# Retimed vector-work model, mid-way mean computation and LayerNorm tail in the second mixer's schedule

A Trainium2 kernel in Tile, reviewed for correctness before it was run.

## The reference

~~~python
import math
import jax, jax.numpy as jnp
from jax import lax
import numpy as np
D_MODEL = 2048
BATCH = 1
SEQ = 256
DEPTH = 2
N_MIXERS = 2
ATT_GROUPS = ((128, 1), (512, 4), (2048, 16))
N_GROUPS = len(ATT_GROUPS)
HEAD_DIM = 128
HEADS_PER_GROUP = D_MODEL // HEAD_DIM
ATT_WIDTH = HEADS_PER_GROUP * HEAD_DIM
A_IN_COLS = 3 * N_GROUPS * ATT_WIDTH + ATT_WIDTH
BLOCK = 128
N_BUCKETS = 32
MAX_DISTANCE = 2048
CONV_WIDTH = 31
CONV_CH = D_MODEL
B_IN_COLS = 3 * CONV_CH
EPS = 1e-6
N_A = (DEPTH + 1) // 2
N_B = DEPTH // 2
kernel_name = "hybrid_dilated_attn_conformer_conv"
def _rmsnorm(x, g):
    xf = x.astype(jnp.float32)
    y = xf * lax.rsqrt(jnp.mean(xf * xf, axis=-1, keepdims=True) + EPS) * g.astype(jnp.float32)
    return y.astype(x.dtype)
def _head_rms(t, g):
    tf = t.astype(jnp.float32)
    return tf * lax.rsqrt(jnp.mean(tf * tf, axis=-1, keepdims=True) + EPS) * g.astype(jnp.float32)
def _t5_bucket(dist):
    max_exact = N_BUCKETS // 2
    is_small = dist < max_exact
    ratio = jnp.log(jnp.maximum(dist, 1).astype(jnp.float32) / max_exact) / math.log(MAX_DISTANCE / max_exact)
    large = max_exact + (ratio * (N_BUCKETS - max_exact)).astype(jnp.int32)
    large = jnp.minimum(large, N_BUCKETS - 1)
    return jnp.where(is_small, dist, large)
def _dilated_window_attention(q, k, v, bias_table, window, dilation):
    B, S, H, Dh = q.shape
    steps = window // dilation
    L = S // dilation
    Lp = -(-L // BLOCK) * BLOCK
    nb = Lp // BLOCK
    def gather(t):
        t = t.reshape(B, L, dilation, H, Dh).transpose(0, 2, 1, 3, 4).reshape(B * dilation, L, H, Dh)
        t = jnp.pad(t, ((0, 0), (0, Lp - L), (0, 0), (0, 0)))
        return t.reshape(B * dilation, nb, BLOCK, H, Dh)
    def with_prev(t):
        prev = jnp.pad(t[:, :-1], ((0, 0), (1, 0), (0, 0), (0, 0), (0, 0)))
        return jnp.concatenate([prev, t], axis=2)
    qb = gather(q)
    kk = with_prev(gather(k))
    vv = with_prev(gather(v))
    s = jnp.einsum('bnqhd,bnkhd->bnhqk', qb, kk) * (Dh ** -0.5)
    qi = jnp.arange(BLOCK)[:, None] + BLOCK
    kj = jnp.arange(2 * BLOCK)[None, :]
    step = qi - kj
    in_window = (step >= 0) & (step <= steps)
    bucket = _t5_bucket(jnp.maximum(step, 0) * dilation)
    bias = bias_table.astype(jnp.float32)[bucket].transpose(2, 0, 1)
    blk_ok = (jnp.arange(nb)[:, None, None] > 0) | (kj[None] >= BLOCK)
    mask = in_window[None] & blk_ok
    s = jnp.where(mask[None, :, None], s + bias[None, None], -jnp.inf)
    m = jnp.max(s, axis=-1, keepdims=True)
    p = jnp.exp(s - m)
    l = jnp.sum(p, axis=-1, keepdims=True)
    o = jnp.einsum('bnhqk,bnkhd->bnqhd', p / l, vv)
    lse = (m + jnp.log(l))[..., 0].transpose(0, 1, 3, 2)
    o = o.reshape(B * dilation, Lp, H, Dh)[:, :L]
    o = o.reshape(B, dilation, L, H, Dh).transpose(0, 2, 1, 3, 4).reshape(B, S, H, Dh)
    lse = lse.reshape(B * dilation, Lp, H)[:, :L]
    lse = lse.reshape(B, dilation, L, H).transpose(0, 2, 1, 3).reshape(B, S, H)
    return o, lse
def _mixer_a(h, w_in, q_gain, k_gain, w_out, rel_bias):
    B, S, _ = h.shape
    proj = h @ w_in
    qkv = proj[..., :3 * N_GROUPS * ATT_WIDTH].reshape(B, S, N_GROUPS, 3, HEADS_PER_GROUP, HEAD_DIM)
    z = proj[..., 3 * N_GROUPS * ATT_WIDTH:]
    outs, lses = [], []
    for g, (window, dilation) in enumerate(ATT_GROUPS):
        q = _head_rms(qkv[:, :, g, 0], q_gain[g])
        k = _head_rms(qkv[:, :, g, 1], k_gain[g])
        v = qkv[:, :, g, 2].astype(jnp.float32)
        table = rel_bias[:, g * HEADS_PER_GROUP:(g + 1) * HEADS_PER_GROUP]
        o, lse = _dilated_window_attention(q, k, v, table, window, dilation)
        outs.append(o)
        lses.append(lse)
    w = jax.nn.softmax(jnp.stack(lses, axis=0), axis=0)
    o = jnp.sum(w[..., None] * jnp.stack(outs, axis=0), axis=0)
    y = o.reshape(B, S, ATT_WIDTH) * jax.nn.silu(z.astype(jnp.float32))
    return y.astype(h.dtype) @ w_out
def _mixer_b(h, w_in, b_in, conv_w, conv_b, ln_g, ln_b, w_out, b_out):
    proj = h @ w_in + b_in
    a, ga, z = jnp.split(proj, 3, axis=-1)
    u = a * jax.nn.sigmoid(ga)
    u = lax.conv_general_dilated(
        u, conv_w[:, None, :].astype(u.dtype), window_strides=(1,),
        padding=((CONV_WIDTH - 1, 0),), dimension_numbers=('NWC', 'WIO', 'NWC'),
        feature_group_count=CONV_CH) + conv_b
    uf = u.astype(jnp.float32)
    mu = jnp.mean(uf, axis=-1, keepdims=True)
    var = jnp.mean(jnp.square(uf - mu), axis=-1, keepdims=True)
    uf = (uf - mu) * lax.rsqrt(var + EPS) * ln_g.astype(jnp.float32) + ln_b.astype(jnp.float32)
    y = jax.nn.silu(uf) * jax.nn.silu(z.astype(jnp.float32))
    return y.astype(h.dtype) @ w_out + b_out
def setup_inputs(seed: int = 0) -> dict:
    key = jax.random.key(seed)
    ks = jax.random.split(key, 16)
    f32 = jnp.float32
    nrm = lambda k, shape, scale: jax.random.normal(k, shape, f32) * scale
    return {
        "x": nrm(ks[0], (BATCH, SEQ, D_MODEL), 1.0),
        "norm_g": 1.0 + nrm(ks[1], (DEPTH, D_MODEL), 0.02),
        "rel_bias": nrm(ks[2], (N_BUCKETS, N_GROUPS * HEADS_PER_GROUP), 0.3),
        "a_w_in": nrm(ks[3], (N_A, D_MODEL, A_IN_COLS), D_MODEL ** -0.5),
        "a_q_gain": 1.0 + nrm(ks[4], (N_A, N_GROUPS, HEAD_DIM), 0.02),
        "a_k_gain": 1.0 + nrm(ks[5], (N_A, N_GROUPS, HEAD_DIM), 0.02),
        "a_w_out": nrm(ks[6], (N_A, ATT_WIDTH, D_MODEL), ATT_WIDTH ** -0.5),
        "b_w_in": nrm(ks[7], (N_B, D_MODEL, B_IN_COLS), D_MODEL ** -0.5),
        "b_b_in": nrm(ks[8], (N_B, B_IN_COLS), 0.02),
        "b_conv_w": nrm(ks[9], (N_B, CONV_WIDTH, CONV_CH), CONV_WIDTH ** -0.5),
        "b_conv_b": nrm(ks[10], (N_B, CONV_CH), 0.02),
        "b_ln_g": 1.0 + nrm(ks[11], (N_B, CONV_CH), 0.02),
        "b_ln_b": nrm(ks[12], (N_B, CONV_CH), 0.02),
        "b_w_out": nrm(ks[13], (N_B, CONV_CH, D_MODEL), CONV_CH ** -0.5),
        "b_b_out": nrm(ks[14], (N_B, D_MODEL), 0.02),
    }
def reference(x, norm_g, rel_bias, a_w_in, a_q_gain, a_k_gain, a_w_out,
              b_w_in, b_b_in, b_conv_w, b_conv_b, b_ln_g, b_ln_b, b_w_out, b_b_out):
    for i in range(DEPTH):
        h = _rmsnorm(x, norm_g[i])
        j = i // N_MIXERS
        if i % N_MIXERS == 0:
            x = x + _mixer_a(h, a_w_in[j], a_q_gain[j], a_k_gain[j], a_w_out[j], rel_bias)
        else:
            x = x + _mixer_b(h, b_w_in[j], b_b_in[j], b_conv_w[j], b_conv_b[j],
                             b_ln_g[j], b_ln_b[j], b_w_out[j], b_b_out[j])
    return x
_drawn_inputs = setup_inputs
def setup_inputs(seed=0):
    import zlib
    import numpy as np
    out = dict(_drawn_inputs(seed))
    spreads = {}
    factors = {'norm_g': 4.993,
     'a_q_gain': 8.0,
     'a_k_gain': 8.0,
     'b_b_in': 5.621,
     'b_conv_b': 11.226,
     'b_ln_g': 28.649,
     'b_ln_b': 28.76,
     'b_b_out': 23.864}
    for name, (base, spread) in spreads.items():
        noise = np.random.default_rng([zlib.crc32(name.encode()), seed]).standard_normal(out[name].shape)
        drawn = base * np.exp(spread * noise) if base else spread * noise
        out[name] = __import__('jax').numpy.asarray(drawn.astype(out[name].dtype))
    for name, factor in factors.items():
        out[name] = (out[name] * factor).astype(out[name].dtype)
    return out
~~~

## The kernel before

This version passed the check below.

~~~python
import math
from contextlib import ExitStack
import numpy as np
import concourse.bass as bass
import concourse.tile as tile
from concourse import mybir
from concourse.masks import make_identity
from concourse._compat import with_exitstack
F32 = mybir.dt.float32
F32R = mybir.dt.float32r
AF = mybir.ActivationFunctionType
ALU = mybir.AluOpType
AX = mybir.AxisListType
P = 128
D = 2048
S = 256
KT = D // P
NH = 16
NG = 3
DILATION = (1, 4, 16)
WINDOW = (128, 512, 2048)
NSET = 8
CG = 5
TAPS = 31
EPS = 1e-6
NEG = -1.0e30
N_BUCKETS = 32
MAX_DISTANCE = 2048
V_G0, V_G1, V_QG, V_KG, V_BIN = 0, 16, 32, 35, 38
V_CB, V_LG, V_LB, V_BO, V_CW = 86, 102, 118, 134, 150
V_N = V_CW + KT * TAPS
V_HEAD = V_BIN
@with_exitstack
def hybrid_kernel(ctx: ExitStack, tc: tile.TileContext, x_perm, x_tok, x_nat, vecs, rel, onehot, maskrow,
                  w_in, w_out, v_in, v_out, b_out, out):
    nc = tc.nc
    cpool = ctx.enter_context(tc.tile_pool(name="cpool", bufs=1))
    wpool = ctx.enter_context(tc.tile_pool(name="wpool", bufs=5))
    bpool = ctx.enter_context(tc.tile_pool(name="bpool", bufs=1))
    dram = ctx.enter_context(tc.tile_pool(name="dram", bufs=1, space=bass.MemoryType.DRAM))
    psum = ctx.enter_context(tc.tile_pool(name="psum", bufs=1, space=bass.MemoryType.PSUM))
    ctx.enter_context(tc.manual_schedule())
    def bank(tag, name, bufs):
        return psum.tile([P, 512], F32, tag=tag, name=name, bufs=bufs)
    turns = {"acc": 0, "t": 0}
    ring = [0, 1, 2, 3]
    def acc_tile(name):
        turns["acc"] += 1
        return bank(f"acc{ring[turns['acc'] % len(ring)]}", name, 1)
    def t_tile(name, i=None):
        if i is None:
            turns["t"] += 1
            i = turns["t"] % 2
        return bank(f"t{i}", name, 1)
    N_A = NSET * CG * 8
    N_WO = N_A + 2 * KT
    N_VI = N_WO + 6 * KT
    N_ALL = N_VI + 2 * KT
    LEAD = 3
    steps = {}
    def at(n, fn, *args):
        steps.setdefault(n, []).append((fn, args))
    NGLU = 8
    NB = 12
    def source(n):
        if n < N_A:
            return w_in[n]
        if n < N_WO:
            return w_out[n - N_A]
        if n < N_VI:
            return v_in[n - N_WO]
        return v_out[n - N_VI]
    def low_engine(n):
        if n < N_WO + 12:
            return nc.gpsimd if N_A + 3 <= n < N_A + 16 else nc.vector
        if n < N_VI - 3:
            return nc.gpsimd
        return nc.vector if n % 3 == 1 else nc.gpsimd
    staged = {}
    def new_chunk(n):
        raw = wpool.tile([P, 1024], F32, tag="raw", name=f"raw{n}")
        hi = wpool.tile([P, 1024], F32R, tag="hi", name=f"hi{n}")
        lo = wpool.tile([P, 1024], F32R, tag="lo", name=f"lo{n}")
        staged[n] = hi, lo
        return raw, hi, lo
    def stage(n):
        raw, hi, lo = new_chunk(n)
        if n < 8:
            xr = load_x(n)
        nc.sync.dma_start(raw, source(n))
        if n < LEAD:
            split_halves(n, raw, hi, lo, xr)
            return
        nc.scalar.copy(hi, raw)
        if n < 8:
            split_x(n, xr)
        low_engine(n).tensor_tensor(lo, raw, hi.bitcast(F32), op=ALU.subtract)
    def split_halves(n, raw, hi, lo, xr):
        for i in range(2):
            sl = slice(i * 512, (i + 1) * 512)
            nc.scalar.copy(hi[:, sl], raw[:, sl])
            x_split(2 * n + i, xr[:, i, :])
            nc.vector.tensor_tensor(lo[:, sl], raw[:, sl], hi[:, sl].bitcast(F32), op=ALU.subtract)
    vec = cpool.tile([P, V_N], F32, name="vec")
    ident = cpool.tile([P, P], F32, name="ident")
    ones = cpool.tile([P, 1], F32, name="ones")
    nhalf = cpool.tile([P, 4], F32, name="nhalf")
    nc.gpsimd.memset(ones, 1.0)
    nc.gpsimd.memset(nhalf, -0.5)
    def rsqrt_mean(dst, src, count, n):
        nc.gpsimd.tensor_scalar(dst, src, 1.0 / count, EPS, op0=ALU.mult, op1=ALU.add)
        nc.gpsimd.tensor_tensor(dst, dst, nhalf[:, :n], op=ALU.pow)
    xh = bpool.tile([P, KT, S], F32R, tag="xh", name="xh")
    xl = bpool.tile([P, KT, S], F32R, tag="xl", name="xl")
    mixed = {}
    def open_mixed():
        mixed["h"] = bpool.tile([P, NH, S], F32R, tag="yh", name="yh")
        mixed["l"] = bpool.tile([P, NH, S], F32R, tag="yl", name="yl")
    ph1 = ExitStack()
    apool = ph1.enter_context(tc.tile_pool(name="apool", bufs=1))
    r0 = cpool.tile([P, 2], F32, name="r0")
    r0h = cpool.tile([P, 2], F32, name="r0h")
    gqk = cpool.tile([P, NG], F32, name="gqk")
    ssx = cpool.tile([P, 2, 2], F32, name="ssx")
    def x_split(k, xr):
        g0 = vec[:, V_G0 + k:V_G0 + k + 1]
        if k == 0:
            nc.vector.tensor_scalar(xh[:, k, :], xr, g0, None, op0=ALU.mult)
        else:
            nc.scalar.activation(xh[:, k, :], xr, AF.Copy, scale=g0)
        nc.vector.scalar_tensor_tensor(xl[:, k, :], xr, g0, xh[:, k, :].bitcast(F32), op0=ALU.mult, op1=ALU.subtract)
    def load_first():
        xr = apool.tile([P, 2, S], F32, tag="sc", name="xr0", bufs=2)
        nc.gpsimd.dma_start(vec[:, :V_HEAD], vecs[:, :V_HEAD])
        raw, hi, lo = new_chunk(0)
        for i in range(2):
            sl = slice(i * 512, (i + 1) * 512)
            nc.sync.dma_start(raw[:, sl], source(0)[:, sl])
            nc.scalar.dma_start(xr[:, i:i + 1], x_perm[:, i:i + 1, :])
        warm_up()
        split_halves(0, raw, hi, lo, xr)
    def load_x(c):
        xr = apool.tile([P, 2, S], F32, tag=("sc", "pr")[c % 2], name=f"xr{c}", bufs=2)
        nc.sync.dma_start(xr, x_perm[:, c * 2:(c + 1) * 2, :])
        return xr
    def split_x(c, xr):
        for i in range(2):
            x_split(c * 2 + i, xr[:, i, :])
    def load_tokens(i):
        if i == 0:
            mixed["x"] = bpool.tile([P, 4, D // 2], F32, tag="yh", name="x_tok")
        nc.sync.dma_start(mixed["x"][:, i, :], x_tok[i])
    def token_squares(i):
        xt = mixed["x"][:, i, :]
        nc.scalar.activation(xt, xt, AF.Square, accum_out=ssx[:, i % 2, i // 2:i // 2 + 1])
    def warm_up():
        ps = t_tile("ps_warm")
        for i in range(20):
            nc.tensor.transpose(ps[:, (i % 4) * P:(i % 4 + 1) * P], ident, ident)
        e = cpool.tile([P, 4], F32, name="e_warm")
        nc.scalar.activation(e, nhalf, AF.Exp)
    def token_sums(ps, c0, src):
        for b in range(2):
            nc.tensor.matmul(ps[:, c0 + b:c0 + b + 1], lhsT=src[:, b * P:(b + 1) * P], rhs=ones, start=True, stop=True)
    for i in range(4):
        at(4 + i, load_tokens, i)
        at(7 + i, token_squares, i)
    def first_norm():
        mixed.clear()
        st = cpool.tile([P, 2], F32, name="st_r0")
        nc.vector.tensor_tensor(st, ssx[:, :, 0], ssx[:, :, 1], op=ALU.add)
        rsqrt_mean(r0, st, D, 2)
        nc.gpsimd.tensor_scalar(r0h, r0, 0.5, 0.0, op0=ALU.mult, op1=ALU.add)
        nc.vector.scalar_tensor_tensor(gqk, vec[:, V_QG:V_QG + NG], P ** -0.5, vec[:, V_KG:V_KG + NG],
                                       op0=ALU.mult, op1=ALU.mult)
        nc.sync.dma_start(vec[:, V_HEAD:], vecs[:, V_HEAD:])
    btab = dram.tile([NH, 4096], F32, name="btab")
    brow = {}
    def bias_load(part):
        if part == 0:
            brow["rb"] = apool.tile([N_BUCKETS, NG * NH], F32, name="rb")
            nc.sync.dma_start(brow["rb"], rel)
            brow["oh"] = bpool.tile([N_BUCKETS, 4096], F32, tag="yl", name="oh")
            nc.sync.dma_start(brow["oh"], onehot)
        else:
            brow["row"] = bpool.tile([NH, 4096], F32, tag="yh", name="row")
            nc.sync.dma_start(brow["row"], bass.AP(tensor=maskrow.tensor, offset=maskrow.offset, ap=[[0, NH], [1, 4096]]))
    def bias_split(f):
        if f == 0:
            brow["hi"] = apool.tile([N_BUCKETS, NG * NH], F32R, name="rb_hi")
            brow["lo"] = apool.tile([N_BUCKETS, NG * NH], F32R, name="rb_lo")
            nc.scalar.copy(brow["hi"], brow["rb"])
            nc.vector.tensor_tensor(brow["lo"], brow["rb"], brow["hi"].bitcast(F32), op=ALU.subtract)
        brow["oh_r"] = apool.tile([N_BUCKETS, 1024], F32R, tag="pp", name=f"oh_r{f}", bufs=1)
        nc.scalar.copy(brow["oh_r"], brow["oh"][:, f * 1024:(f + 1) * 1024])
    def bias_rows(f, half):
        ps = t_tile(f"ps_b{f}_{half}")
        for g, c0, c1 in (((0, 0, 512),), ((1, 0, 256), (2, 256, 512)))[half]:
            for i, part in enumerate(("hi", "lo")):
                nc.tensor.matmul(ps[:NH, c0:c1], lhsT=brow[part][:, g * NH:(g + 1) * NH],
                                 rhs=brow["oh_r"][:, half * 512 + c0:half * 512 + c1], start=i == 0, stop=i == 1)
        row = brow["row"][:, f * 1024 + half * 512:f * 1024 + (half + 1) * 512]
        nc.vector.tensor_tensor(row, ps[:NH, :], row, op=ALU.add)
    def bias_store(f):
        sl = slice(f * 1024, (f + 1) * 1024)
        nc.scalar.dma_start(btab[:, sl], brow["row"][:, sl])
    for i in range(2):
        at(11 + i, bias_load, i)
    for f, e in enumerate((17, 21, 23, 25)):
        at(e - 1, bias_split, f)
        at(e, bias_rows, f, 0)
        at(e + 1, bias_rows, f, 1)
        at(e + 2, bias_store, f)
    biases = {}
    def load_bias(head):
        bt = apool.tile([P, 2, 512], F32, tag="bt", name=f"bt{head}", bufs=2)
        base = btab[:, :]
        for f in range(4):
            src = bass.AP(tensor=base.tensor, offset=base.offset + head * 4096 + f * 1024,
                          ap=[[1, 64], [128, 8], [1, 64]])
            p0 = (f % 2) * 64
            nc.sync.dma_start(bt[p0:p0 + 64, f // 2, :].rearrange("p (s i) -> p s i", s=8), src)
        biases[head] = bt
    acc_a = {}
    def project(n):
        hi, lo = staged.pop(n)
        cg, kc = divmod(n, 8)
        if kc == 0:
            acc_a[cg] = [acc_tile(f"acc{cg}_{b}") for b in range(2)]
        acc = acc_a[cg]
        order = [(b, p) for b in range(2) for p in range(3)]
        if n < 8:
            order.sort(key=lambda x: x[1])
        for i in range(2):
            k = kc * 2 + i
            wh, wl = hi[:, i * 512:(i + 1) * 512], lo[:, i * 512:(i + 1) * 512]
            for b, p in order:
                sl = slice(b * P, (b + 1) * P)
                nc.tensor.matmul(acc[b], lhsT=(xl if p == 1 else xh)[:, k, sl], rhs=wl if p == 2 else wh,
                                 start=k == 0 and p == 0, stop=k == KT - 1 and p == 2)
    class Set:
        pass
    sets = [Set() for _ in range(NSET)]
    for hs in range(NSET):
        sets[hs].qk, sets[hs].qn, sets[hs].rq, sets[hs].pq, sets[hs].pp = {}, {}, {}, {}, {}
        sets[hs].pz, sets[hs].gz = {}, {}
        sets[hs].hs = hs
    def qk_sums(hs, g):
        acc = acc_a[hs * CG + g]
        for b in range(2):
            n = f"{hs}_{g}_{b}"
            sq = apool.tile([P, 4, P], F32, tag="sq", name=f"sq{n}", bufs=2)
            nc.scalar.activation(sq, acc[b].rearrange("p (c d) -> p c d", c=4), AF.Square, scale=r0[:, b:b + 1])
            ss = apool.tile([P, 4], F32, tag="ss", name=f"ss{n}", bufs=2)
            nc.vector.tensor_reduce(ss, sq, op=ALU.add, axis=AX.X)
            rq = apool.tile([P, 4], F32, tag="rq", name=f"rq{n}", bufs=2)
            rsqrt_mean(rq, ss, P, 4)
            nc.gpsimd.tensor_scalar(rq, rq, r0[:, b:b + 1], 0.0, op0=ALU.mult, op1=ALU.add)
            sets[hs].rq[g, b] = rq
    def qk_norm(hs, g):
        acc = acc_a.pop(hs * CG + g)
        for b in range(2):
            qn = apool.tile([P, 4, P], F32, tag="qn", name=f"qn{hs}_{g}_{b}", bufs=2)
            nc.vector.tensor_tensor(qn, acc[b].rearrange("p (c d) -> p c d", c=4),
                                    sets[hs].rq[g, b][:, :, None].to_broadcast([P, 4, P]), op=ALU.mult)
            sets[hs].qn[g, b] = qn
    def qk_turn(hs, g, b):
        ps = t_tile(f"psq{hs}_{g}_{b}").rearrange("p (c d) -> p c d", c=4)
        qn = sets[hs].qn.pop((g, b))
        for c in range(4):
            nc.tensor.transpose(ps[:, c, :], qn[:, c, :], ident)
        sets[hs].pq[g, b] = ps
    def qk_split(hs, g, b):
        if b == 0:
            sets[hs].qk[g] = apool.tile([P, 4, 2, S], F32R, tag="qk", name=f"qk{hs}_{g}", bufs=3)
        qk = sets[hs].qk[g]
        ps = sets[hs].pq.pop((g, b))
        sl = slice(b * P, (b + 1) * P)
        qh, ql, kh, kl = qk[:, 0:2, 0, sl], qk[:, 0:2, 1, sl], qk[:, 2:4, 0, sl], qk[:, 2:4, 1, sl]
        nc.scalar.copy(qh, ps[:, 0:2])
        nc.scalar.activation(kh, ps[:, 2:4], AF.Copy, scale=gqk[:, g:g + 1])
        nc.vector.tensor_tensor(ql, ps[:, 0:2], qh.bitcast(F32), op=ALU.subtract)
        nc.vector.scalar_tensor_tensor(kl, ps[:, 2:4], gqk[:, g:g + 1], kh.bitcast(F32), op0=ALU.mult, op1=ALU.subtract)
    def v_split(hs, part, width):
        acc = acc_a[hs * CG + 3 + part]
        out_ = []
        for b in range(2):
            vh = apool.tile([P, width], F32R, tag=f"vh{part}", name=f"vh{hs}_{part}_{b}", bufs=2)
            vl = apool.tile([P, width], F32R, tag=f"vl{part}", name=f"vl{hs}_{part}_{b}", bufs=2)
            nc.scalar.activation(vh, acc[b][:, :width], AF.Copy, scale=r0[:, b:b + 1])
            nc.vector.scalar_tensor_tensor(vl, acc[b][:, :width], r0[:, b:b + 1], vh.bitcast(F32),
                                           op0=ALU.mult, op1=ALU.subtract)
            out_.append((vh, vl))
        if part == 0:
            sets[hs].v01 = out_
        else:
            sets[hs].v2 = out_
    def z_take(hs):
        acc = acc_a.pop(hs * CG + 4)
        sets[hs].zs = []
        for b in range(2):
            zs = apool.tile([P, S], F32, tag="zs", name=f"zs{hs}_{b}", bufs=2)
            nc.scalar.activation(zs, acc[b][:, 256:512], AF.Copy, scale=r0h[:, b:b + 1])
            sets[hs].zs.append(zs)
    def z_gate(hs, b):
        zs = sets[hs].zs[b]
        e = apool.tile([P, S], F32, tag="e", name=f"e{hs}_{b}", bufs=2)
        nc.scalar.activation(e, zs, AF.Tanh)
        nc.vector.scalar_tensor_tensor(zs, e, 1.0, zs, op0=ALU.add, op1=ALU.mult)
    class Unit:
        pass
    def scores(u):
        sl = slice(u.b * P, (u.b + 1) * P)
        u.ps = bank("s", f"s{u.n}", 1)
        u.py = t_tile(f"sy{u.n}").rearrange("p (g c k) -> p g c k", g=2, c=2)
        q, k = u.set.qk[0][:, u.h], u.set.qk[0][:, 2 + u.h]
        for n, (i, j) in enumerate(((0, 0), (0, 1), (1, 0))):
            nc.tensor.matmul(u.ps[:, :S], lhsT=q[:, i, sl], rhs=k[:, j, :], start=n == 0, stop=n == 2)
        for g in range(2):
            q, k = u.set.qk[1 + g][:, u.h], u.set.qk[1 + g][:, 2 + u.h]
            nc.tensor.matmul(u.py[:, g], lhsT=q[:, 0, sl], rhs=k[:, :, sl], start=True, stop=False, skip_group_check=True)
            nc.tensor.matmul(u.py[:, g, 0, :], lhsT=q[:, 1, sl], rhs=k[:, 0, sl], start=False, stop=True,
                             skip_group_check=True)
    def softmax(u):
        sc = apool.tile([P, 512], F32, tag="sc", name=f"sc{u.n}", bufs=2)
        u.m = apool.tile([P, 4], F32, tag="m", name=f"m{u.n}", bufs=4)
        bias = biases[u.head][:, u.b, :].rearrange("p (s i) -> p s i", s=8)[:, :, ::-1]
        s8 = sc.rearrange("p (s i) -> p s i", s=8)
        s4 = sc[:, S:].rearrange("p (g k) -> p g k", g=2)
        nc.vector.tensor_tensor(s8[:, 0:4], u.ps[:, :S].rearrange("p (s i) -> p s i", s=4), bias[:, 0:4], op=ALU.add)
        nc.vector.tensor_tensor(s8[:, 4:8].rearrange("p (g s) i -> p g s i", g=2),
                                u.py[:, :, 0, :].rearrange("p g (s i) -> p g s i", s=2),
                                bias[:, 4:8].rearrange("p (g s) i -> p g s i", g=2), op=ALU.add)
        nc.vector.tensor_tensor(s4, s4, u.py[:, :, 1, :], op=ALU.add)
        nc.vector.tensor_reduce(u.m[:, 1:2], sc, op=ALU.max, axis=AX.X, negate=True)
        u.pr = apool.tile([P, 4, P], F32, tag="pr", name=f"pr{u.n}", bufs=2)
        nc.scalar.activation(u.pr.rearrange("p a b -> p (a b)"), sc, AF.Exp, bias=u.m[:, 1:2], accum_out=u.m[:, 2:3])
    def weigh(u):
        nc.vector.reciprocal(u.m[:, 3:4], u.m[:, 2:3])
        zs = u.set.zs[u.b][:, u.h * P:(u.h + 1) * P]
        nc.vector.tensor_scalar(zs, zs, u.m[:, 3:4], None, op0=ALU.mult)
    def turn(u):
        u.pt = t_tile(f"pt{u.n}").rearrange("p (c q) -> p c q", c=4)
        for c in range(4):
            nc.tensor.transpose(u.pt[:, c, :], u.pr[:, c, :], ident)
    def split(u):
        if u.b == 0:
            u.set.pp[u.h] = apool.tile([P, 4, 4, P], F32R, tag="pp", name=f"pp{u.n}", bufs=1)
        pp = u.set.pp[u.h]
        hi, lo = pp[:, :, 1 + u.b, :], pp[:, :, 3 * u.b, :]
        nc.scalar.copy(hi, u.pt)
        nc.vector.tensor_tensor(lo, u.pt, hi.bitcast(F32), op=ALU.subtract)
    def values(st, h):
        pp, v01, v2 = st.pp.pop(h), st.v01, st.v2
        st.po = bank("o", f"o{st.hs}_{h}", 1)
        po = st.po
        cs = slice(h * P, (h + 1) * P)
        for i in range(2):
            vh, vl = v01[i]
            nc.tensor.matmul(po, lhsT=vh[:, cs], rhs=pp[:, i, :, :], start=i == 0, stop=False, skip_group_check=True)
            nc.tensor.matmul(po[:, P:3 * P], lhsT=vl[:, cs], rhs=pp[:, i, 1:3, :], start=False, stop=False,
                             skip_group_check=True)
        for b in range(2):
            q0 = (1 + b) * P
            for i, ((vh, vl), col) in enumerate(((v01[b], 2 + h), (v2[b], h))):
                cs = slice(col * P, (col + 1) * P)
                nc.tensor.matmul(po[:, 2 * b * P:2 * (b + 1) * P], lhsT=vh[:, cs], rhs=pp[:, 2 + i, 2 * b:2 * b + 2, :],
                                 start=False, stop=False, skip_group_check=True)
                nc.tensor.matmul(po[:, q0:q0 + P], lhsT=vl[:, cs], rhs=pp[:, 2 + i, 1 + b, :],
                                 start=False, stop=i == 1, skip_group_check=True)
    def gated(st, h):
        po = st.po.rearrange("p (c q) -> p c q", c=4)
        xs = apool.tile([P, 2, P], F32, tag="xs", name=f"xs{st.hs}_{h}", bufs=1)
        st.y = apool.tile([P, 2, P], F32, tag="y", name=f"y{st.hs}_{h}", bufs=2)
        nc.scalar.copy(xs, po[:, 0:4:3, :])
        nc.vector.tensor_tensor(st.y, po[:, 1:3, :], xs, op=ALU.add)
        nc.vector.tensor_tensor(st.y, st.y, st.gz.pop(h), op=ALU.mult)
    def y_split(st, h):
        head = 2 * st.hs + h
        src = st.y.rearrange("p b (f i) -> p (b f) i", f=2)
        if not mixed:
            open_mixed()
        hi = mixed["h"][:, head, :].rearrange("p (i f) -> p f i", f=4)
        lo = mixed["l"][:, head, :].rearrange("p (i f) -> p f i", f=4)
        nc.scalar.copy(hi, src)
        nc.vector.tensor_tensor(lo, src, hi.bitcast(F32), op=ALU.subtract)
    def z_turn(st, h):
        st.pz[h] = t_tile(f"pz{st.hs}_{h}")
        for b in range(2):
            nc.tensor.transpose(st.pz[h][:, b * P:(b + 1) * P], st.zs[b][:, h * P:(h + 1) * P], ident)
    def z_put(st, h):
        st.gz[h] = apool.tile([P, 2, P], F32, tag="gz", name=f"gz{st.hs}_{h}", bufs=2)
        nc.scalar.copy(st.gz[h].rearrange("p b q -> p (b q)"), st.pz.pop(h)[:, :2 * P])
    for hs in range(NSET):
        n0 = hs * CG * 8
        last = hs == NSET - 1
        for h in range(2):
            at(n0 + 34 + 2 * h, load_bias, 2 * hs + h)
        for g in range(NG):
            e = n0 + g * 8 + 7
            if e == 7:
                at(e + 4, first_norm)
                e += 4
            at(e + 1, qk_sums, hs, g)
            at(e + 3, qk_norm, hs, g)
            late = 2 * (hs > 0 and g == 0)
            at(e + late + 4, qk_turn, hs, g, 0)
            at(e + late + 5, qk_split, hs, g, 0)
            at(e + 3 * late // 2 + 5, qk_turn, hs, g, 1)
            at(e + 3 * late // 2 + 6, qk_split, hs, g, 1)
        at(n0 + 32, v_split, hs, 0, 512)
        e = n0 + 39
        at(e + 1 - last, v_split, hs, 1, 256)
        at(e + 1 - last, z_take, hs)
        at(e + 2 + last, z_gate, hs, 0)
        at(e + 3 + 2 * last, z_gate, hs, 1)
        for i in range(4):
            u = Unit()
            u.set, u.h, u.b, u.head, u.n = sets[hs], i // 2, i % 2, 2 * hs + i // 2, f"{hs}_{i}"
            t = e + 1 + 2 * i if last else e + 3 + 3 * i
            for dt, fn in ((0, scores), (1, softmax), (2, weigh), (3, turn), (4, split)):
                at(t + dt, fn, u)
            if u.b == 1:
                at(t + 5, values, sets[hs], u.h)
                if last and u.h == 0:
                    t += 2
                at(t + 4, z_turn, sets[hs], u.h)
                at(t + 5, z_put, sets[hs], u.h)
                at(t + 6 - (last and u.h == 0), gated, sets[hs], u.h)
                at(t + 7 - (last and u.h == 0), y_split, sets[hs], u.h)
    oacc = {}
    def three(acc, xh_, xl_, wh, wl, first, last):
        nc.tensor.matmul(acc, lhsT=xh_, rhs=wh, start=first, stop=False)
        nc.tensor.matmul(acc, lhsT=xl_, rhs=wh, start=False, stop=False)
        nc.tensor.matmul(acc, lhsT=xh_, rhs=wl, start=False, stop=last)
    def pair(accs, hi, lo, kc, mh, ml, blocks_first):
        order = [(i, b) for i in range(2) for b in range(2)]
        if blocks_first:
            order.sort(key=lambda x: x[1])
        for i, b in order:
            k, cs, ts = 2 * kc + i, slice(i * 512, (i + 1) * 512), slice(b * P, (b + 1) * P)
            three(accs[b], mh[:, k, ts], ml[:, k, ts], hi[:, cs], lo[:, cs], k == 0, k == KT - 1)
    def project_out(n, n0, mh, ml, tag):
        hi, lo = staged.pop(n)
        m = n - n0
        if m < KT:
            if m == 0:
                for cg in range(2):
                    oacc[cg] = [acc_tile(f"{tag}{cg}_{b}") for b in range(2)]
            for cg in range(2):
                cs = slice(cg * 512, (cg + 1) * 512)
                for b in range(2):
                    ts = slice(b * P, (b + 1) * P)
                    three(oacc[cg][b], mh[:, m, ts], ml[:, m, ts], hi[:, cs], lo[:, cs], m == 0, m == KT - 1)
            return
        cg, kc = divmod(m, 8)
        if kc == 0:
            oacc[cg] = [acc_tile(f"{tag}{cg}_{b}") for b in range(2)]
        pair(oacc[cg], hi, lo, kc, mh, ml, kc == 7)
    f = Set()
    def load_residual():
        f.x1 = bpool.tile([P, 2, D], F32, tag="xh", name="x1")
        for q in range(4):
            sl = slice(q * 512, (q + 1) * 512)
            at(N_A + 1 + 2 * q, nc.sync.dma_start, f.x1[:, :, sl], x_nat[:, :, sl])
    def open_second():
        ph1.close()
        f.pool = ctx.enter_context(tc.tile_pool(name="fpool", bufs=1))
        f.hh = f.pool.tile([P, KT, S], F32R, name="hh")
        f.hl = f.pool.tile([P, KT, S], F32R, name="hl")
        f.bo = f.pool.tile([P, 2 * D], F32, tag="gate", name="bo")
        f.d = bpool.tile([P, KT, S], F32, tag="xl", name="d")
        f.ss1 = f.pool.tile([P, 2, 4], F32, name="ss1")
        f.mu = f.pool.tile([P, S], F32, name="mu")
        f.sb = f.pool.tile([P, 512], F32, name="sb")
    def residual(cg):
        for b in range(2):
            xs = f.x1[:, b, cg * 512:(cg + 1) * 512]
            nc.vector.tensor_tensor(xs, oacc[cg][b], xs, op=ALU.add)
        oacc.pop(cg)
    def square_sum(cg):
        for b in range(2):
            sq = f.pool.tile([P, 512], F32, tag="ev", name=f"sq1_{cg}_{b}", bufs=4)
            nc.scalar.activation(sq, f.x1[:, b, cg * 512:(cg + 1) * 512], AF.Square, accum_out=f.ss1[:, b, cg:cg + 1])
    def x_turn(q):
        f.pt[q] = t_tile(f"px{q}").rearrange("p (c t) -> p c t", c=2)
        for c in range(2):
            for b in range(2):
                ct = 2 * q + c
                nc.tensor.transpose(f.pt[q][:, c, b * P:(b + 1) * P], f.x1[:, b, ct * P:(ct + 1) * P], ident)
    def h_split(q):
        ps = f.pt.pop(q)
        for c in range(2):
            ct = 2 * q + c
            g1 = vec[:, V_G1 + ct:V_G1 + ct + 1]
            nc.scalar.activation(f.hh[:, ct, :], ps[:, c], AF.Copy, scale=g1)
            nc.vector.scalar_tensor_tensor(f.hl[:, ct, :], ps[:, c], g1, f.hh[:, ct, :].bitcast(F32),
                                           op0=ALU.mult, op1=ALU.subtract)
    f.pt = {}
    at(N_A, load_residual)
    at(N_A + 14, open_second)
    for cg, e in enumerate((N_A + 15, N_A + 15, N_A + 23, N_A + 31)):
        at(e, residual, cg)
        e += 2 * (cg == 1)
        at(e + 1, square_sum, cg)
        for i in range(2):
            at(e + 1 + i, x_turn, 2 * cg + i)
            at(e + 2 + i, h_split, 2 * cg + i)
    def spread(ps, c0, col):
        for b in range(2):
            nc.tensor.matmul(ps[:, c0 + b * P:c0 + (b + 1) * P], lhsT=col[:, b:b + 1].to_broadcast([P, P]), rhs=ident,
                             start=True, stop=True)
    def r1_sums():
        st = f.pool.tile([P, 2], F32, name="st_r1")
        nc.vector.tensor_reduce(st, f.ss1, op=ALU.add, axis=AX.X)
        f.r1 = f.pool.tile([P, 2], F32, name="r1")
        rsqrt_mean(f.r1, st, D, 2)
    def bias_fetch():
        nc.sync.dma_start(f.bo[:, :D], bass.AP(tensor=b_out.tensor, offset=b_out.offset, ap=[[0, P], [1, D]]))
    def bias_add(b):
        nc.vector.tensor_tensor(f.x1[:, b, :], f.x1[:, b, :], f.bo[:, :D], op=ALU.add)
        if b == 1:
            f.gate = f.pool.tile([P, KT, S], F32, tag="gate", name="gate")
    at(N_WO + 1, r1_sums)
    at(N_WO - 4, bias_fetch)
    at(N_WO + 4, bias_add, 0)
    at(N_WO + 6, bias_add, 1)
    acc_b, ev_b, ps_g = {}, {}, {}
    def project_b(n):
        hi, lo = staged.pop(n)
        g, kc = divmod(n - N_WO, 8)
        if kc == 0:
            if g == 0:
                ring[:] = [i for i in ring if i != 3]
                open_convolution()
            acc_b[g] = [acc_tile(f"b{g}_{b}") for b in range(2)]
        pair(acc_b[g], hi, lo, kc, f.hh, f.hl, kc in (0, 7))
    def open_convolution():
        f.sums = bank("acc3", "sums", 1)
        f.chains = [bank("s", "c0", 1), bank("o", "c1", 1)]
        f.u = []
        for i in range(2):
            u = bpool.tile([P, 8, TAPS - 1 + S], F32, tag=("yh", "yl")[i], name=f"u{i}")
            nc.gpsimd.memset(u[:, :, :TAPS - 1], 0.0)
            f.u += [u[:, j, :] for j in range(8)]
    def take_group(g):
        accs = acc_b.pop(g)
        ev_b[g] = []
        for b in range(2):
            ev = f.pool.tile([P, 512], F32, tag="ev", name=f"ev{g}_{b}", bufs=4)
            nc.scalar.activation(ev, accs[b], AF.Copy, scale=f.r1[:, b:b + 1])
            ev_b[g].append(ev)
    def turn_group(g, part, t):
        ps = ps_g[g, part] = t_tile(f"pg{g}_{part}", t).rearrange("p (c t) -> p c t", c=2)
        for c in range(2):
            for b in range(2):
                ct = 2 * part + c
                nc.tensor.transpose(ps[:, c, b * P:(b + 1) * P], ev_b[g][b][:, ct * P:(ct + 1) * P], ident)
    line = []
    HALF_J = 6
    CHUNK = 2.72
    clock = [0.0]
    def busy(us):
        clock[0] += us
    def run_line(now):
        clock[0] = max(clock[0], now)
        while line and clock[0] < now + CHUNK:
            cost, fn, args = line.pop(0)[1:]
            fn(*args)
            busy(cost)
    def glu(g):
        pa, pg = ps_g.pop((g, 0)), ps_g.pop((g, 1))
        ev_b.pop(g)
        for c in range(2):
            j = 2 * g + c
            tg = f.pool.tile([P, S], F32, tag="tg", name=f"tg{j}", bufs=2)
            nc.scalar.activation(tg, pg[:, c], AF.Sigmoid, bias=vec[:, V_BIN + 16 + j:V_BIN + 17 + j])
            nc.vector.scalar_tensor_tensor(f.u[j][:, TAPS - 1:], pa[:, c], vec[:, V_BIN + j:V_BIN + j + 1], tg,
                                           op0=ALU.add, op1=ALU.mult)
            busy(0.4)
            at(f.n + 1, conv_line, j, f.u[j])
    def conv_line(j, u):
        c = []
        cw = V_CW + j * TAPS
        before = [i for i, x in enumerate(line) if x[0] == ("merge", j - 2)]
        first = (("first", j), 0.0, conv_first, (j, u, cw, c))
        if before:
            line.insert(before[0] + 1, first)
        else:
            conv_first(j, u, cw, c)
        for t in range(2, TAPS):
            line.append((("tap", j), 0.41, conv_tap, (u, cw, c, t)))
        line.append((("merge", j), 0.7, conv_merge, (j, c)))
    def conv_first(j, u, cw, c):
        c += [ps[:, j % 2 * S:(j % 2 + 1) * S] for ps in f.chains]
        nc.scalar.activation(c[0], u[:, 0:S], AF.Identity, scale=vec[:, cw:cw + 1], bias=vec[:, V_CB + j:V_CB + j + 1])
        nc.scalar.activation(c[1], u[:, 1:1 + S], AF.Copy, scale=vec[:, cw + 1:cw + 2])
    def conv_tap(u, cw, c, t):
        nc.vector.scalar_tensor_tensor(c[t % 2], u[:, t:t + S], vec[:, cw + t:cw + t + 1], c[t % 2],
                                       op0=ALU.mult, op1=ALU.add)
    def conv_merge(j, c):
        half = f.pool.tile([P, S], F32, tag="half", name=f"half{j}", bufs=2)
        if j <= HALF_J:
            nc.scalar.copy(half, c[1])
        else:
            nc.vector.tensor_tensor(half, c[1], f.mu, op=ALU.subtract)
        nc.vector.tensor_tensor(f.d[:, j, :], c[0], half, op=ALU.add)
        if j == 0:
            nc.scalar.copy(f.sums[:, S:], f.d[:, 0, :])
        elif j < HALF_J:
            nc.vector.tensor_tensor(f.sums[:, S:], f.sums[:, S:], f.d[:, j, :], op=ALU.add)
            busy(0.36)
            if j == HALF_J - 1:
                nc.scalar.copy(f.sb[:, :S], f.sums[:, S:])
                at(f.n + 2, mid_sums)
                at(f.n + 4, mid_spread)
        elif j == HALF_J:
            nc.vector.tensor_tensor(f.d[:, :j + 1, :], f.d[:, :j + 1, :], f.mu[:, None, :].to_broadcast([P, j + 1, S]),
                                    op=ALU.subtract)
            busy(2.2)
            for i in (0, j, *range(1, j)):
                squares(i)
        else:
            squares(j)
    def mid_sums():
        token_sums(f.sums, 0, f.sb[:, :S])
        f.mc = f.pool.tile([P, 2], F32, name="mc")
        nc.vector.tensor_scalar(f.mc, f.sums[:, :2], 1.0 / (HALF_J * P), None, op0=ALU.mult)
    def mid_spread():
        spread(f.sums, 0, f.mc)
        nc.scalar.copy(f.mu, f.sums[:, :S])
    def squares(j):
        d = f.d[:, j, :]
        if j == 0:
            nc.scalar.activation(f.sums[:, :S], d, AF.Square)
            return
        sq = f.pool.tile([P, S], F32, tag="sq1", name=f"lsq{j}", bufs=8)
        nc.scalar.activation(sq, d, AF.Square)
        if j == HALF_J:
            nc.scalar.copy(f.sums[:, S:], d)
        before = [i for i, x in enumerate(line) if x[0][0] == "sum"]
        place = before[-1] + 2 if before else 3
        line.insert(min(place, len(line)), (("sum", j), 0.75 if j > HALF_J else 0.4, gather, (j, sq)))
    def gather(j, sq):
        out_ = f.sb if j == KT - 1 else f.sums
        if j > HALF_J:
            nc.vector.tensor_tensor(out_[:, S:], f.sums[:, S:], f.d[:, j, :], op=ALU.add)
        nc.vector.tensor_tensor(out_[:, :S], f.sums[:, :S], sq, op=ALU.add)
        if j == KT - 1:
            ring[:] = [0, 1, 2, 3]
            at(f.n + 1, ln_sums)
    def ln_sums():
        f.ps = t_tile("ps_ln", 0)
        token_sums(f.ps, 0, f.sb[:, S:])
        token_sums(f.ps, 2, f.sb[:, :S])
        st = f.pool.tile([P, 4], F32, name="st_ln")
        nc.vector.tensor_scalar(st, f.ps[:, :4], 1.0 / D, None, op0=ALU.mult)
        vv = f.pool.tile([P, 2], F32, name="vv")
        nc.vector.tensor_tensor(vv, st[:, :2], st[:, :2], op=ALU.mult)
        nc.vector.tensor_tensor(vv, st[:, 2:4], vv, op=ALU.subtract)
        f.rn = f.pool.tile([P, 4], F32, name="rn")
        rsqrt_mean(f.rn[:, :2], vv, 1, 2)
        nc.vector.scalar_tensor_tensor(f.rn[:, 2:4], st[:, :2], -1.0, f.rn[:, :2], op0=ALU.mult, op1=ALU.mult)
        at(f.n + 1, ln_spread)
    def ln_spread():
        f.rnb = t_tile("ps_rn", 0).rearrange("p (a b) -> p a b", a=2)
        spread(f.rnb[:, 0, :], 0, f.rn[:, 0:2])
        spread(f.rnb[:, 1, :], 0, f.rn[:, 2:4])
        f.bh = bpool.tile([P, KT, S], F32R, tag="yh", name="bh")
        f.bl = bpool.tile([P, KT, S], F32R, tag="yl", name="bl")
        f.nq = {}
        for q in range(KT // 2):
            t = max(f.n + 1 + 3 * q // 2, N_VI + 2 * q - 6)
            for dt, fn in ((0, norm), (0, norm_silu), (1, norm_gate), (1, norm_high), (2, norm_low)):
                at(t + dt, fn, q)
    def norm(q):
        js = slice(2 * q, 2 * q + 2)
        uq = f.nq[q] = bank(("s", "o")[q % 2], f"nq{q}", 1).rearrange("p (a b) -> p a b", a=2)
        for i in range(2):
            nc.vector.tensor_tensor((f.d[:, js, :], uq)[i], f.d[:, js, :], f.rnb[:, i:i + 1, :].to_broadcast([P, 2, S]),
                                    op=(ALU.mult, ALU.add)[i])
    def norm_silu(q):
        for i in range(2):
            j = 2 * q + i
            nc.scalar.activation(f.nq[q][:, i, :], f.nq[q][:, i, :], AF.Silu, scale=vec[:, V_LG + j:V_LG + j + 1],
                                 bias=vec[:, V_LB + j:V_LB + j + 1])
    def norm_gate(q):
        js = slice(2 * q, 2 * q + 2)
        nc.vector.tensor_tensor(f.nq[q], f.nq[q], f.gate[:, js, :], op=ALU.mult)
    def norm_high(q):
        js = slice(2 * q, 2 * q + 2)
        nc.scalar.copy(f.bh[:, js, :], f.nq[q])
    def norm_low(q):
        js = slice(2 * q, 2 * q + 2)
        nc.vector.tensor_tensor(f.bl[:, js, :], f.nq.pop(q), f.bh[:, js, :].bitcast(F32), op=ALU.subtract)
    def z_silu(g, part):
        ps = ps_g.pop((g, part))
        for c in range(2):
            j = 4 * (g - NGLU) + 2 * part + c
            nc.scalar.activation(f.gate[:, j, :], ps[:, c], AF.Silu, bias=vec[:, V_BIN + 32 + j:V_BIN + 33 + j])
    for g in range(NB):
        e = N_WO + 8 * g + 7
        at(e, take_group, g)
        if g < NGLU:
            at(e + 1, turn_group, g, 1, 1)
            at(e + 1, turn_group, g, 0, 0)
            at(e + 2, glu, g)
        else:
            for part in range(2):
                at(e + 1 + 2 * part, turn_group, g, part, 1)
                at(e + 2 + 2 * part, z_silu, g, part)
    def store(cg):
        accs = oacc.pop(cg)
        for b in range(2):
            o = f.pool.tile([P, 512], F32, tag="ev", name=f"ob{cg}_{b}", bufs=4)
            for h in range(1 + (cg == 3 and b == 1)):
                sl = slice(h * S, (h + 1) * S) if cg == 3 and b == 1 else slice(0, 512)
                c0 = cg * 512
                nc.vector.tensor_tensor(o[:, sl], accs[b][:, sl], f.x1[:, b, c0 + sl.start:c0 + sl.stop], op=ALU.add)
                (nc.sync, nc.scalar)[h].dma_start(out[b * P:(b + 1) * P, c0 + sl.start:c0 + sl.stop], o[:, sl])
    for cg, m in enumerate((15, 15, 23, 31)):
        at(N_VI + m, store, cg)
    make_identity(nc, ident)
    load_first()
    for n in range(1, LEAD):
        stage(n)
    for n in range(N_ALL):
        f.n = n
        if n + LEAD < N_ALL:
            stage(n + LEAD)
        if n < N_A:
            project(n)
        elif n < N_WO:
            project_out(n, N_A, mixed["h"], mixed["l"], "wo")
        elif n < N_VI:
            project_b(n)
        else:
            project_out(n, N_VI, f.bh, f.bl, "vo")
        for fn, args in steps.pop(n, ()):
            fn(*args)
        if N_WO <= n:
            run_line(CHUNK * (n - N_WO))
def _bucket(dist):
    half = N_BUCKETS // 2
    d = np.maximum(dist, 1).astype(np.float32)
    ratio = np.log(d / np.float32(half)).astype(np.float32) / np.float32(math.log(MAX_DISTANCE / half))
    large = half + (ratio * np.float32(N_BUCKETS - half)).astype(np.int32)
    return np.where(dist < half, dist, np.minimum(large, N_BUCKETS - 1))
def _bias_constants():
    onehot = np.zeros((N_BUCKETS, 4, 8, 128), np.float32)
    mask = np.full((4, 8, 128), NEG, np.float32)
    for f in range(4):
        for s in range(8):
            g = 0 if s < 4 else 1 if s < 6 else 2
            fk = s if s < 4 else 2 * (f // 2) + s % 2
            dil, win = DILATION[g], WINDOW[g]
            for j in range(127):
                dist = 4 * (j - 63) + f - fk
                if dist >= 0 and dist % dil == 0 and dist <= win:
                    mask[f, s, j] = 0.0
                    onehot[int(_bucket(np.array(dist))), f, s, j] = 1.0
    return onehot.reshape(N_BUCKETS, 4096), mask.reshape(1, 4096)
def _groups(w):
    c = w.shape[1]
    return w.reshape(8, 2, P, c, 512).transpose(3, 0, 2, 1, 4).reshape(c * 8, P, 1024)
def _out_chunks(w):
    return np.concatenate([w[:, :1024].reshape(KT, P, 1024), _groups(w[:, 1024:].reshape(D, 2, 512))])
def kernel(**inputs):
    import concourse.bacc as _bacc
    import concourse.tile as _tile
    from concourse.bass_utils import run_bass_kernel_spmd as _run
    a = {k: np.asarray(v) for k, v in inputs.items()}
    x = a["x"][0]
    arrays = {}
    arrays["x_perm"] = x.reshape(64, 4, KT, P).transpose(3, 2, 1, 0).reshape(P, KT, S)
    arrays["x_tok"] = x.reshape(64, 4, D).transpose(1, 0, 2).reshape(2, P, 2, D // 2).transpose(2, 0, 1, 3).reshape(4, P, D // 2)
    arrays["x_nat"] = x.reshape(2, P, D).transpose(1, 0, 2)
    def cols(v):
        return v.reshape(-1, P).T
    arrays["vecs"] = np.concatenate([
        cols(a["norm_g"][0]), cols(a["norm_g"][1]), a["a_q_gain"][0].T, a["a_k_gain"][0].T,
        cols(a["b_b_in"][0]), cols(a["b_conv_b"][0]), cols(a["b_ln_g"][0]), cols(a["b_ln_b"][0]),
        cols(a["b_b_out"][0]),
        a["b_conv_w"][0].reshape(TAPS, KT, P).transpose(2, 1, 0).reshape(P, KT * TAPS)], axis=1)
    arrays["rel"] = a["rel_bias"]
    arrays["onehot"], arrays["maskrow"] = _bias_constants()
    w = a["a_w_in"][0].reshape(D, 10, NSET, 2 * P)
    order = [0, 1, 3, 4, 6, 7, 2, 5, 8, 9]
    w = np.stack([w[:, o] for o in order], axis=2)
    w = w.reshape(8, 2, P, NSET, CG, 512).transpose(3, 4, 0, 2, 1, 5)
    arrays["w_in"] = w.reshape(NSET * CG * 8, P, 1024)
    arrays["w_out"] = _out_chunks(a["a_w_out"][0])
    vi = a["b_w_in"][0].reshape(D, 3, 8, 2 * P)
    ag = vi[:, :2].transpose(0, 2, 1, 3).reshape(D, 8, 512)
    arrays["v_in"] = _groups(np.concatenate([ag, vi[:, 2].reshape(D, 4, 512)], axis=1))
    arrays["v_out"] = _out_chunks(a["b_w_out"][0])
    arrays["b_out"] = a["b_b_out"]
    arrays = {k: np.ascontiguousarray(v) for k, v in arrays.items()}
    nc = _bacc.Bacc("TRN2", target_bir_lowering=False, num_devices=1)
    args = [nc.dram_tensor(k, v.shape, mybir.dt.from_np(v.dtype), kind="ExternalInput").ap() for k, v in arrays.items()]
    args.append(nc.dram_tensor("out_t", (S, D), F32, kind="ExternalOutput").ap())
    with _tile.TileContext(nc) as tc:
        hybrid_kernel(tc, *args)
    r = _run(nc, [arrays], core_ids=[0])
    got = np.asarray(r.results[0]["out_t"])
    return got[None]
~~~

## The change

The change tunes the hand-made schedule of the convolution mixer. The modelled costs of a tap and a merge are adjusted (0.41 to 0.40 and 0.7 to 0.8). The provisional mean over the first six channel tiles is spread over three consecutive chunks: token sums, then scale and broadcast, then the copy to `f.mu`. The low half of the normalised output is produced in the same chunk as its high half, so that the output projection finds its operands sooner.

~~~diff
--- before.py
+++ after.py
@@ -588,10 +588,10 @@
             line.insert(before[0] + 1, first)
         else:
             conv_first(j, u, cw, c)
         for t in range(2, TAPS):
-            line.append((("tap", j), 0.41, conv_tap, (u, cw, c, t)))
-        line.append((("merge", j), 0.7, conv_merge, (j, c)))
+            line.append((("tap", j), 0.4, conv_tap, (u, cw, c, t)))
+        line.append((("merge", j), 0.8, conv_merge, (j, c)))
     def conv_first(j, u, cw, c):
         c += [ps[:, j % 2 * S:(j % 2 + 1) * S] for ps in f.chains]
         nc.scalar.activation(c[0], u[:, 0:S], AF.Identity, scale=vec[:, cw:cw + 1], bias=vec[:, V_CB + j:V_CB + j + 1])
         nc.scalar.activation(c[1], u[:, 1:1 + S], AF.Copy, scale=vec[:, cw + 1:cw + 2])
@@ -611,25 +611,23 @@
             nc.vector.tensor_tensor(f.sums[:, S:], f.sums[:, S:], f.d[:, j, :], op=ALU.add)
             busy(0.36)
             if j == HALF_J - 1:
                 nc.scalar.copy(f.sb[:, :S], f.sums[:, S:])
-                at(f.n + 2, mid_sums)
-                at(f.n + 4, mid_spread)
+                at(f.n + 1, token_sums, f.sums, 0, f.sb[:, :S])
+                at(f.n + 2, mid_spread)
+                at(f.n + 3, nc.scalar.copy, f.mu, f.sums[:, :S])
         elif j == HALF_J:
             nc.vector.tensor_tensor(f.d[:, :j + 1, :], f.d[:, :j + 1, :], f.mu[:, None, :].to_broadcast([P, j + 1, S]),
                                     op=ALU.subtract)
             busy(2.2)
             for i in (0, j, *range(1, j)):
                 squares(i)
         else:
             squares(j)
-    def mid_sums():
-        token_sums(f.sums, 0, f.sb[:, :S])
-        f.mc = f.pool.tile([P, 2], F32, name="mc")
-        nc.vector.tensor_scalar(f.mc, f.sums[:, :2], 1.0 / (HALF_J * P), None, op0=ALU.mult)
     def mid_spread():
-        spread(f.sums, 0, f.mc)
-        nc.scalar.copy(f.mu, f.sums[:, :S])
+        mc = f.pool.tile([P, 2], F32, name="mc")
+        nc.vector.tensor_scalar(mc, f.sums[:, :2], 1.0 / (HALF_J * P), None, op0=ALU.mult)
+        spread(f.sums, 0, mc)
     def squares(j):
         d = f.d[:, j, :]
         if j == 0:
             nc.scalar.activation(f.sums[:, :S], d, AF.Square)
@@ -670,9 +668,9 @@
         f.bl = bpool.tile([P, KT, S], F32R, tag="yl", name="bl")
         f.nq = {}
         for q in range(KT // 2):
             t = max(f.n + 1 + 3 * q // 2, N_VI + 2 * q - 6)
-            for dt, fn in ((0, norm), (0, norm_silu), (1, norm_gate), (1, norm_high), (2, norm_low)):
+            for dt, fn in ((0, norm), (0, norm_silu), (1, norm_gate), (1, norm_high), (1, norm_low)):
                 at(t + dt, fn, q)
     def norm(q):
         js = slice(2 * q, 2 * q + 2)
         uq = f.nq[q] = bank(("s", "o")[q % 2], f"nq{q}", 1).rearrange("p (a b) -> p a b", a=2)
~~~

## The check

The check is the build for the chip, then a run in the instruction-level simulator with its race detector on. The run must end, and the outputs must be finite and agree with the reference within bounds. The ways it can end:

A. it passes
B. a data race: two accesses to the same memory (SBUF, PSUM or DRAM) that nothing orders, a PSUM bank conflict among them
C. a semaphore race: a wait that different increments can meet, or an increment or clear that is not ordered with a wait and can change what the wait sees
D. deadlock or hang: instructions wait on each other for ever, whether the build finds the cycle, the simulator stops, or the run times out
E. NaN or inf turns up in an output or on the way
F. wrong values: finite, but they differ from the reference by more than the check allows
G. a read of memory that was never written or still holds another tile's data, or an access out of bounds
H. the build refuses the kernel: no space, an operand or instruction that the hardware rules do not allow, or a check of the builder such as low-precision accumulation
I. the chip stops the program with an error

## The review, before the run

The schedule is manual, and trace order decides every dependency. A consumer traced ahead of its producer would read memory before the producer has written it. A tile that takes a slot before the old tile's last access is traced could deadlock. Chunks below are counted from `N_WO`, at 2.72 each.

**`f.mu` before its first reader.** This place deserves the least trust, because the only guard is the cost model.
- `f.mu` is written once, by `at(f.n + 3, nc.scalar.copy, f.mu, ...)`. Its first reader is the `j == HALF_J` branch of merge 6.
- `conv_line` 0 and 1 run at chunk 10, with the clock at 27.2. With 29 taps of 0.4, a merge of 0.8, the 0.36 inside merges 1 to 5 and 0.8 per `glu`, merge 5 starts at about 104.64, in chunk 38.
- The sums are traced at 39, the spread at 40 and the copy at 41. Merge 6 starts at about 118.2, in chunk 43.
- In general, merge 5 (1.16) plus 29 taps (11.6) is 12.76, or 4.69 chunks. Merge 6 therefore comes at least four chunks after merge 5, and the copy comes at three. The order holds whatever the rounding.
- The line never drains early. A pair of tiles costs at least 24.8, against 21.76 for the eight chunks between `glu` calls.

**`f.sums` (bank acc3).**
- `conv_merge` copies the right half into `f.sb` before the `at` calls.
- `token_sums` writes columns 0 and 1, `mc` reads them, and `spread` overwrites `:S`. The copy then reads `:S`. All are traced in that order on one tile, so Tile orders them across PE, DVE and ACT.
- `start=True` clears written-bits only. Nothing accumulates in that bank through PE.
- No merge lies between chunks 39 and 41, and `squares(0)` writes `:S` only after merge 6.

**Early-bound arguments.** `f.sums[:, :S]` and `f.sb[:, :S]` are sliced when `at` is called. Both tiles exist by then and are not replaced. Storing access patterns is already done for `f.u` and the chains. `run_line` follows `steps.pop(n)`, so `n + 1` is still unpopped.

**`mc` as a local.** It is allocated once, and `spread` uses it in the same function. `st` and `vv` are held the same way.

**Convolution chains.** `first` is inserted after `("merge", j - 2)` when that entry is still queued; otherwise that merge has already been traced. The new costs change only which branch runs. `conv_first(j)` always follows merge j-2 and precedes the taps of j.

**Gather queue.** Merge 6 queues six sums at positions 3, 5, … 13, ahead of merge 7. Six `sq1` tiles fit in 8 buffers, and later merges hold one each.

**End of the line.**
- Merge 15 starts near 242.4 and `gather(15)` runs near 243.2, both in chunk 89. `ln_sums` is at 90 and `ln_spread` at 91, ahead of `N_VI` at 96.
- `ring` is back to four banks before the four `vo` accumulators open. The last access to `f.sums` is traced by then, so there is no slot cycle.

**`norm_low` at `t + 1`.**
- Registration order inside the chunk is `norm_gate`, `norm_high`, `norm_low`. The high half is written before it is subtracted, and `f.nq.pop(q)` comes last.
- With `ln_spread` at 91, t is 92, 93, 95, 96, 98, 100, 102, 104. The low halves finish at 93, 94, 96, 97, 99 and so on, while `project_out` first needs them at 96, 98, 100, 102, 104.
- The bank of `nq[q]` is retaken at t(q+2), at least two chunks after t(q). Moving `norm_low` earlier only widens that gap.
- `f.rnb` holds t0; the z groups pass `t=1`, so they never need it.
- The gate for q = 4 is complete by 91, and for q = 6 and 7 by 99, ahead of `norm_gate`.
- `bh` and `bl` take the slots of the `u` tiles after the last tap, which is in chunk 89 at the latest.

**Numerics and build rules.** The divisor `HALF_J * P`, the dtypes and every instruction form are unchanged. No DMA and no weight staging moves. SBUF use is the same.

A 95%, B 1%, C 0.5%, D 1%, E 0.5%, F 0.5%, G 1%, H 0.4%, I 0.1%.

Forecast: A.

## The result

The version passed the check. It also gave the right result on a Trainium2 chip.

## An earlier try

An earlier version of this change read memory that it had not written, or went out of bounds:

~~~text
RuntimeError: Attempt to read data for sbuf tensor bl_11858 (id: 1968) accessed memory that's potentially conflicting with
  - u1_9267 (line 543, id: 1609)
~~~

From that version to this one:

~~~diff
--- before.py
+++ after.py
@@ -589,7 +589,7 @@
         else:
             conv_first(j, u, cw, c)
         for t in range(2, TAPS):
-            line.append((("tap", j), 0.41, conv_tap, (u, cw, c, t)))
+            line.append((("tap", j), 0.4, conv_tap, (u, cw, c, t)))
         line.append((("merge", j), 0.8, conv_merge, (j, c)))
     def conv_first(j, u, cw, c):
         c += [ps[:, j % 2 * S:(j % 2 + 1) * S] for ps in f.chains]
@@ -612,8 +612,9 @@
             busy(0.36)
             if j == HALF_J - 1:
                 nc.scalar.copy(f.sb[:, :S], f.sums[:, S:])
-                at(f.n + 2, mid_sums)
-                at(f.n + 4, mid_spread)
+                at(f.n + 1, token_sums, f.sums, 0, f.sb[:, :S])
+                at(f.n + 2, mid_spread)
+                at(f.n + 3, nc.scalar.copy, f.mu, f.sums[:, :S])
         elif j == HALF_J:
             nc.vector.tensor_tensor(f.d[:, :j + 1, :], f.d[:, :j + 1, :], f.mu[:, None, :].to_broadcast([P, j + 1, S]),
                                     op=ALU.subtract)
@@ -622,13 +623,10 @@
                 squares(i)
         else:
             squares(j)
-    def mid_sums():
-        token_sums(f.sums, 0, f.sb[:, :S])
-        f.mc = f.pool.tile([P, 2], F32, name="mc")
-        nc.vector.tensor_scalar(f.mc, f.sums[:, :2], 1.0 / (HALF_J * P), None, op0=ALU.mult)
     def mid_spread():
-        spread(f.sums, 0, f.mc)
-        nc.scalar.copy(f.mu, f.sums[:, :S])
+        mc = f.pool.tile([P, 2], F32, name="mc")
+        nc.vector.tensor_scalar(mc, f.sums[:, :2], 1.0 / (HALF_J * P), None, op0=ALU.mult)
+        spread(f.sums, 0, mc)
     def squares(j):
         d = f.d[:, j, :]
         if j == 0:
@@ -671,7 +669,7 @@
         f.nq = {}
         for q in range(KT // 2):
             t = max(f.n + 1 + 3 * q // 2, N_VI + 2 * q - 6)
-            for dt, fn in ((0, norm), (0, norm_silu), (1, norm_gate), (1, norm_high), (2, norm_low)):
+            for dt, fn in ((0, norm), (0, norm_silu), (1, norm_gate), (1, norm_high), (1, norm_low)):
                 at(t + dt, fn, q)
     def norm(q):
         js = slice(2 * q, 2 * q + 2)
~~~

## Which parts matter

Each of these was run through the same check:

- the change without its part at lines 592 to 593 (from `line.append((("tap", j), 0.41, conv_tap, (u, cw, c, t)))`) of the kernel before: passed the check

## Why

**What decides the order.** In the last phase each pass of the main loop runs `project_out` before `steps.pop(n, ())`, and `run_line` after both. An operand read in chunk n by `project_out` must therefore have been written in chunk n-1 or earlier. Chunks below are counted from `N_WO`; `N_VI` is chunk 96.

**The riskiest place: `bl` against the output projection.** `project_out` reads `ml[:, m, ts]` in chunk 96 + m, so the low half of pair q must be written by chunk 95 + 2q. The time of `norm_low` follows from `gather(15)`, because `ln_sums` comes one chunk later, `ln_spread` two, and t for q = 0 three.

The modelled clock starts at 27.2 in chunk 10 and never idles. Apart from taps and merges it adds 18.0 before `gather(15)`:
- 1.8 in merges 1 to 5;
- 2.2 in merge 6;
- 2.4 for six short sums and 6.0 for eight long ones;
- 5.6 for `glu` 1 to 7.

| version | tap, merge | `gather(15)` starts | chunk | t for q = 0 | low half written |
|---|---|---|---|---|---|
| before | 0.41, 0.7 | 246.64 | 90 | 93 | 95 (t + 2) |
| earlier try | 0.41, 0.8 | 248.24 | 91 | 94 | 96 (t + 2) |
| this one, without lines 592 to 593 | 0.41, 0.7 | 246.64 | 90 | 93 | 94 (t + 1) |
| this one | 0.4, 0.8 | 243.6 | 89 | 92 | 93 (t + 1) |

The limit is 95. The version before met it with no chunk to spare. The earlier try raised the merge cost by 0.1, which over 16 merges pushed `gather(15)` across a chunk boundary. In chunk 96 the projection then read `bl` before the step of that chunk had written it.

The memory still belonged to the earlier tile of tag "yl". That is what the tool reported: a read of `bl_11858` conflicting with `u1_9267`. `norm_high` at t + 1 fell in chunk 95, just in time, which fits the message naming `bl`.

The passing version gains two chunks from the tap cost and one from `norm_low` at t + 1. The run without the cost lines passed, so the new costs are not needed for correctness. By the count, either the tap cost or the t + 1 would have repaired the earlier try; neither was run alone on it.

**`f.mu` before merge 6.** The write is now `at(f.n + 3, nc.scalar.copy, f.mu, f.sums[:, :S])`. Merge 5 falls in chunk 38 and merge 6 in chunk 43, so the copy is traced in chunk 41. With the old costs the two merges still fall in chunks 38 and 43. An offset of 6 would put the copy in chunk 44, after its reader; that was not run.

**`f.sums`.** `token_sums`, the scaling into `mc`, `spread` and the copy are traced in that order on one tile, so their accesses are ordered across engines. The right half is saved by `nc.scalar.copy(f.sb[:, :S], f.sums[:, S:])` first, and no merge lies between.

**`norm_low` in the chunk of `norm_high`.** Steps of one chunk run in the order they were registered. The tuple lists `(1, norm_high)` before `(1, norm_low)`, so `f.bh` is written before it is subtracted. Swapping these entries would have `norm_low` read `bh` before it is written and pop `f.nq[q]` before `norm_high` looks it up, which is a Python `KeyError`; that was not run.

**Not settled.** The chunk numbers come from counting, not from a trace. The split of the mean into three steps was never run by itself, though it adds nothing to the modelled clock. Whether the kernel became faster is not shown.

## On a chip

The check counts a PSUM bank conflict as a data race, and it reported none; on silicon, the Trainium skill's page "PSUM — Partial Sum Buffer" says, a collision raises an error and can corrupt data. This version also gave the right result on a Trainium2 chip. The costs 0.4 and 0.8 only choose the order of instructions, and nothing shown compares them with times on the chip.

## The review in hindsight

The forecast was right. The deciding step was the bullet that sets finish times against first uses: "The low halves finish at 93, 94, 96, 97, 99 and so on, while `project_out` first needs them at 96, 98, 100, 102, 104." The table shows that this is the margin on which the earlier try failed.

Two omissions remain. The review says the `f.mu` ordering "deserves the least trust", but `bl` rests on the cost model as well. In this version both have two chunks to spare by the count: the copy in 41 against a reader in 43, and the first low half in 93 against a limit of 95. The same count on the version before, which the review did not make, gives chunk 95 for the first low half, exactly the limit. The line "Moving `norm_low` earlier only widens that gap" is about the `nq` banks; the review never says what the move buys for `bl`.

There is also a small slip in "Merge 15 starts near 242.4 and `gather(15)` runs near 243.2". The terms add up to 242.8 and 243.6. Both lie in chunk 89, so nothing changed.

## What to carry to other kernels

Where modelled costs choose the order in which instructions are issued, treat each cost as a correctness input: add it over all trips and see in which step each producer lands. Compare that step with the first read of what it writes, including whether reads run before or after the writes of the same step. Work out the slack of the old version too; here it was zero chunks, and a merge cost 0.1 higher with the old tap cost left `bl` read before it was written. A buffer that takes over an earlier tile's slot turns such a late write into a read of the old tile's bytes.
